# A change to a kernel

A Trainium2 kernel in raw Bass. Each change is traced through the code before it is run; then its result is given, and at the end why.

## The inputs

From the reference program:

~~~python
D_MODEL = 1024
BATCH = 1
SEQ = 1024
DEPTH = 1
DEC_BATCH = 1
DEC_SEQ = 256
PAST_LEN = 128
N_MEM = 256
EPS = 1e-6
HG_HEADS = 4
HG_DK = D_MODEL // 8
HG_DV = D_MODEL // 8
HG_WIDTH = HG_HEADS * HG_DV
HG_CHUNK = 64
DA_HEADS = 4
DA_DK = D_MODEL // 16
DA_DV = 2 * DA_DK
DA_WIDTH = DA_HEADS * DA_DV
Q_BLOCK = 128
MIX_WIDTH = HG_WIDTH + DA_WIDTH
IN_COLS = 3 * HG_HEADS * HG_DK + 2 * HG_HEADS * HG_DV + 2 * DA_HEADS * 2 * DA_DK + DA_HEADS * DA_DV
CA_HEADS = 4
CA_DH = D_MODEL // CA_HEADS
N_GROUPS = 4
EXP_PER_GROUP = 8
N_EXPERTS = N_GROUPS * EXP_PER_GROUP
TOP_K = 2
D_EXPERT = D_MODEL // 2
MOE_BLOCK = 128
kernel_name = 'hymba_hgrn2_diffattn_hmoe_encoder'
_drawn_inputs = setup_inputs
def setup_inputs(seed: int = 0) -> dict:
    key = jax.random.key(seed)
    ks = jax.random.split(key, 32)
    nrm = jax.random.normal
    f32 = jnp.float32
    def gain(k, shape):
        return 1.0 + 0.02 * nrm(k, shape, f32)
    return {
        'x_prompt': nrm(ks[0], (BATCH, SEQ, D_MODEL), f32),
        'x_sample': nrm(ks[1], (DEC_BATCH, DEC_SEQ, D_MODEL), f32),
        'mem_prompt': nrm(ks[2], (BATCH, N_MEM, D_MODEL), f32),
        'mem_sample': nrm(ks[3], (DEC_BATCH, N_MEM, D_MODEL), f32),
        'g_mix': gain(ks[4], (DEPTH, D_MODEL)),
        'w_in': nrm(ks[5], (DEPTH, D_MODEL, IN_COLS), f32) * D_MODEL ** -0.5,
        'hg_lb': 0.1 * nrm(ks[6], (DEPTH + 1, HG_HEADS * HG_DK), f32),
        'g_hg': gain(ks[7], (DEPTH, HG_HEADS * HG_DV)),
        'lam_q1': 0.1 * nrm(ks[8], (DEPTH, DA_DK), f32),
        'lam_k1': 0.1 * nrm(ks[9], (DEPTH, DA_DK), f32),
        'lam_q2': 0.1 * nrm(ks[10], (DEPTH, DA_DK), f32),
        'lam_k2': 0.1 * nrm(ks[11], (DEPTH, DA_DK), f32),
        'g_da': gain(ks[12], (DEPTH, DA_DV)),
        'w_out': nrm(ks[13], (DEPTH, MIX_WIDTH, D_MODEL), f32) * MIX_WIDTH ** -0.5,
        'g_ca': gain(ks[14], (DEPTH, D_MODEL)),
        'g_mem': gain(ks[15], (DEPTH, D_MODEL)),
        'w_cq': nrm(ks[16], (DEPTH, D_MODEL, D_MODEL), f32) * D_MODEL ** -0.5,
        'w_ckv': nrm(ks[17], (DEPTH, D_MODEL, 2 * D_MODEL), f32) * D_MODEL ** -0.5,
        'w_co': nrm(ks[18], (DEPTH, D_MODEL, D_MODEL), f32) * D_MODEL ** -0.5,
        'g_ffn': gain(ks[19], (DEPTH, D_MODEL)),
        'w_rg': nrm(ks[20], (DEPTH, D_MODEL, N_GROUPS), f32) * D_MODEL ** -0.5,
        'b_rg': 0.01 * nrm(ks[21], (DEPTH, N_GROUPS), f32),
        'w_re': nrm(ks[22], (DEPTH, D_MODEL, N_EXPERTS), f32) * D_MODEL ** -0.5,
        'b_re': 0.01 * nrm(ks[23], (DEPTH, N_EXPERTS), f32),
        'w_gate': nrm(ks[24], (DEPTH, N_EXPERTS, D_MODEL, D_EXPERT), f32) * D_MODEL ** -0.5,
        'w_up': nrm(ks[25], (DEPTH, N_EXPERTS, D_MODEL, D_EXPERT), f32) * D_MODEL ** -0.5,
        'w_down': nrm(ks[26], (DEPTH, N_EXPERTS, D_EXPERT, D_MODEL), f32) * D_EXPERT ** -0.5,
        'g_final': gain(ks[27], (D_MODEL,)),
    }
def setup_inputs(seed=0):
    import zlib
    import numpy as np
    out = dict(_drawn_inputs(seed))
    spreads = {}
    factors = {'hg_lb': 4.495,
     'g_hg': 3.741,
     'lam_k1': 5.238,
     'lam_q2': 5.681,
     'g_da': 3.013,
     'g_ca': 7.345,
     'g_mem': 6.88,
     'b_rg': 64.0,
     'b_re': 29.008,
     'g_final': 9.645,
     'g_ffn': 8.0}
    for name, (base, spread) in spreads.items():
        noise = np.random.default_rng([zlib.crc32(name.encode()), seed]).standard_normal(out[name].shape)
        drawn = base * np.exp(spread * noise) if base else spread * noise
        out[name] = __import__('jax').numpy.asarray(drawn.astype(out[name].dtype))
    for name, factor in factors.items():
        out[name] = (out[name] * factor).astype(out[name].dtype)
    return out
~~~

## The kernel

This version passes the check below. Parts that the changes do not touch are left out, as marked.

~~~python
import math
from contextlib import ExitStack
import concourse.bass as bass
from concourse import mybir
F32 = mybir.dt.float32
F32R = mybir.dt.float32r
I32 = mybir.dt.int32
U32 = mybir.dt.uint32
ALU = mybir.AluOpType
ACT = mybir.ActivationFunctionType
AX = mybir.AxisListType
ds = bass.ds
# ... lines 13 to 15 left out
SEQ_P, SEQ_S, N_MEM = 1024, 256, 256
# ... lines 17 to 28 left out
D_EXP = 512
# ... lines 30 to 42 left out
class Mem:
# ... lines 44 to 60 left out
    def sem(self, name):
        self.sems.append(self.nc.alloc_semaphore(f"{self.tag}_{name}"))
        return self.sems[-1]
# ... lines 64 to 83 left out
    at = 0
# ... lines 85 to 90 left out
        at = stop + 1
# ... lines 92 to 100 left out
BY_TOKEN = ("v", "g", "dv")
# ... lines 102 to 106 left out
def front(nc, tag, sources, gain, hg_lb, lam_vecs, ident, eps, lb, one_minus_lb, lb_minus_one, lam, weight, out,
# ... lines 108 to 116 left out
    first_step = [g * tiles for g in range(len(BY_TOKEN))]
    chunk_in_step = {first_step[g] + c: (g + 1) * chunks + c for g in range(len(BY_TOKEN) - 1) for c in range(chunks)}
# ... lines 119 to 121 left out
    out_rounds = {tiles: (0, 1), tiles + 1: (2, 3), tiles + 2: (4,), tiles + 3: (5, 6), tiles + 4: (7,)}
# ... lines 123 to 139 left out
    with Mem(nc, tag) as m:
# ... lines 141 to 157 left out
        raw = m.over("raw", at + 36864, [P, 2, 2, group_size])
# ... lines 159 to 187 left out
        first_raw_in = [m.sem(f"first_raw_in{u}") for u in range(2)]
        w_in, acc_read, stored, x_in, out_in, out_stored = (
            [m.sem(f"{name}{u}") for u in range(2)] for name in ("w_in", "acc_read", "stored", "x_in", "out_in", "out_stored"))
        (out_high_done, out_low_done, next_in, next_high_done, mem_stored, ones_done, where_done,
         where_i_done, high_done, low_done, mm_done, clamp_done, sig_done, one_done) = (m.sem(name) for name in (
# ... lines 193 to 195 left out
        (zero_done, ident_done, g_in, rstd_done, xn_done, turned, x_high_done, x_low_done, lb_in, lb_shifted, lb_exp_done,
         lb_done, vecs_in, prods_done, sums_done, lam_exp_done) = (m.sem(name) for name in (
             "zero_done", "ident_done", "g_in", "rstd_done", "xn_done", "turned", "x_high_done", "x_low_done",
             "lb_in", "lb_shifted", "lb_exp_done", "lb_done", "vecs_in", "prods_done", "sums_done", "lam_exp_done"))
        first_pair_in = m.sem("first_pair_in")
        pair_in = [m.sem(f"pair_in{u}") for u in range(2)]
        chunk_stored = [m.sem(f"chunk_stored{c}") for c in range(CHUNKS_OF_PAIR)]
        sums_in, sums_stored = ([m.sem(f"{s}{n}") for n in range(len(sum_chunks))] for s in ("sums_in", "sums_stored"))
        running_sums_done = m.sem("running_sums_done")
        lf_stored = [m.sem(f"lf_stored{u}") for u in range(3)]
        (s_raw_done, s_high_done, s_ready, t_done, slot_high_done, slot_ready, slot_used, p1_ready, p1_copied, c11_done, u4_done,
         sample_ready, sample_copied, u2_done, u3_done, c22_done, c12_done, c21_done, part_clamp_done, part_sig_done,
         part_done, lf_done) = (m.sem(name) for name in (
# ... lines 209 to 217 left out
        def chunk_raw(c):
            return first_raw[:, c % 2] if c in (2, 3) else raw[:, c % 2]
# ... lines 220 to 256 left out
        with nc.Block() as block:
            @block.sync
            def _(sp):
# ... lines 260 to 263 left out
                def load_chunk(c):
# ... lines 265 to 268 left out
                    done = first_raw_in if c in (2, 3) else w_in
# ... lines 270 to 384 left out
            def _(act):
# ... lines 386 to 412 left out
                def round_chunk(c):
# ... lines 414 to 416 left out
                    else:
                        act.wait_ge(w_in[c % 2], 16 * max(c // 2, 1))
                    if g >= 2:
                        act.wait_ge(mm_done, first_step[g - 1])
# ... lines 421 to 434 left out
                def round_out(r):
                    act.wait_ge(out_in[r % 2], 16 * (r // 2 + 1))
                    if r >= 2:
                        act.wait_ge(out_stored[r % 2], 32 * (r // 2))
                    act.activation(out_high[:, r % 2], out_raw[:, r % 2], ACT.Copy).then_inc(out_high_done, 1)
# ... lines 440 to 442 left out
                def round_slot(p, i):
# ... lines 444 to 447 left out
                    elif i == 0:
                        act.wait_ge(mm_done, first_step[2])
# ... lines 450 to 465 left out
                def sigmoid(p, c):
# ... lines 467 to 476 left out
                    if pairs[p][0] in GATES:
# ... lines 478 to 482 left out
                            act.wait_ge(lf_stored[g % 3], 16 * (g // 3))
                        for h, cols in heads_of(p, c):
                            done = act.activation(staged_lf[:, g % 3, cols], part[:, cols], ACT.Ln,
                                                  scale=one_minus_lb[:, h:h + 1], bias=lb[:, h:h + 1])
                        done.then_inc(lf_done, 1)
                find_rstd(0)
                round_chunk(0)
                round_x(0)
                find_rstd(1)
                round_chunk(1)
                round_chunk(2)
                round_x(1)
                round_chunk(3)
                find_rstd(2)
                for n in range(tiles):
                    if 2 * n + 3 < NT:
                        find_rstd(2 * n + 3)
                    if 2 * n + 2 < NT:
                        round_x(2 * n + 2)
                    if 2 * n + 4 < NT:
                        find_rstd(2 * n + 4)
                    copy_out(n)
                    if 2 * n + 3 < NT:
                        round_x(2 * n + 3)
                    if n in chunk_in_step:
                        round_chunk(chunk_in_step[n])
                act.wait_ge(lb_shifted, 1)
                act.activation(lb_e[:], lb_rows[:], ACT.Exp).then_inc(lb_exp_done, 1)
                act.wait_ge(sums_done, 1)
                act.activation(lam_e[:], lam_ps, ACT.Exp).then_inc(lam_exp_done, 1)
                for n, (g, kind, j) in enumerate(steps):
                    if n < tiles:
                        continue
                    if n in chunk_in_step:
                        round_chunk(chunk_in_step[n])
                    if first_mem < n <= first_mem + mem_tiles:
                        round_mem(n - first_mem - 1)
                    if first_mem <= n < first_mem + mem_tiles:
                        find_mem_rstd(n - first_mem)
                    if kind in SILUS:
                        wide_sigmoid(n)
                    else:
                        copy_out(n)
                    if n == first_step[2]:
                        round_s(S1)
                    if n == first_step[2] + 1:
                        for i in range(8):
                            round_slot(0, i)
                        round_s(S3)
                    if n == first_step[2] + 3:
                        round_s(S2)
                    if n == first_step[2] + 4:
                        round_s(S4)
                    for r in out_rounds.get(n, ()):
                        round_out(r)
                for p in range(len(pairs)):
                    copy_p1(p)
                    sigmoid(p - 1, 3)
                    sigmoid(p - 1, 4)
                    round_next(p, 0)
                    round_next(p, 1)
                    sigmoid(p, 0)
                    round_next(p, 2)
                    round_next(p, 3)
                    sigmoid(p, 1)
                    round_next(p, 4)
                    round_next(p, 5)
                    if p == last_pair:
                        act.wait_ge(next_in, 32)
                        act.wait_ge(slot_used, 8 * p + 3)
                        for i, (_, high_of, _) in enumerate(next_split):
                            act.activation(high_of[:], next_raw[:, i], ACT.Copy).then_inc(next_high_done, 1)
                    copy_sample(p)
                    round_next(p, 6)
                    sigmoid(p, 2)
                    round_next(p, 7)
            @block.vector
            def _(dve):
                dve.memset(one[:], 1.0).then_inc(one_done, 1)
                dve.memset(ones[:], 1.0)
                dve.wait_ge(g_in, 16)
                def scale(t):
                    dve.wait_ge(rstd_done, t + 1)
                    if t >= 2:
                        dve.wait_ge(turned, t - 1)
                    dve.scalar_tensor_tensor(xn[t % 2][:], x[t % 2][:], rstd[:, t:t + 1], g_row[:], ALU.mult,
                                             ALU.mult).then_inc(xn_done, 1)
                def scale_mem(j):
                    t = NT + j
                    if j == 0:
                        dve.wait_ge(g_in, 32)
                    dve.wait_ge(rstd_done, t + 1)
                    dve.scalar_tensor_tensor(xn[0][:], x[0][:], rstd[:, t:t + 1], g_row[:], ALU.mult,
# ... lines 576 to 601 left out
                def subtract_out(r):
                    dve.wait_ge(out_high_done, r + 1)
                    dve.tensor_tensor(out_low[:, r % 2], out_raw[:, r % 2], out_high[:, r % 2].bitcast(F32),
                                      ALU.subtract).then_inc(out_low_done, 1)
# ... lines 606 to 682 left out
                def finish(p, c):
# ... lines 684 to 689 left out
                    else:
                        for h, cols in heads_of(p, c):
                            done = dve.tensor_scalar(chunk_of[:, c, cols], sig[:, n % 3, cols], lb_minus_one[:, h:h + 1],
# ... lines 693 to 716 left out
                    for t in (2 * n + 2, 2 * n + 3):
                        if t + 1 < NT:
                            scale(t + 1)
                        if t < NT:
                            low_x(t)
                    if n in chunk_in_step:
                        subtract_chunk(chunk_in_step[n])
                dve.wait_ge(lb_in, 32)
                dve.tensor_tensor(lb_top[:], lb_rows[:, 0], lb_rows[:, 1], ALU.max)
                dve.wait_ge(vecs_in, 64)
                dve.tensor_tensor(prods[:], vecs[:, 0:2], vecs[:, 2:4], ALU.mult).then_inc(prods_done, 1)
                dve.drain()
                dve.tensor_tensor(lb_rows[:], lb_rows[:], lb_top[:].unsqueeze(1).to_broadcast([P, 2, HEADS]),
                                  ALU.subtract).then_inc(lb_shifted, 1)
                dve.wait_ge(lb_exp_done, 1)
                dve.tensor_tensor(lb_total[:], lb_e[:, 0], lb_e[:, 1], ALU.add)
                dve.drain()
                dve.reciprocal(lb_total[:], lb_total[:])
                dve.drain()
                dve.tensor_tensor(lb[:], lb_e[:, 0], lb_total[:], ALU.mult)
                dve.drain()
                dve.tensor_scalar(one_minus_lb[:], lb[:], -1.0, 1.0, ALU.mult, ALU.add)
                dve.tensor_scalar(lb_minus_one[:], lb[:], -1.0, None, ALU.add)
                dve.drain()
                dve.sem_inc(lb_done, 1)
                dve.wait_ge(lam_exp_done, 1)
                dve.tensor_tensor(lam[:], lam_e[:, 0:1], lam_e[:, 1:2], ALU.subtract)
                dve.drain()
                dve.tensor_scalar(lam[:], lam[:], LAM_INIT, None, ALU.add)
                for n, (g, kind, j) in enumerate(steps[:first_step[2]]):
                    if n < tiles:
                        continue
                    if n in chunk_in_step:
                        subtract_chunk(chunk_in_step[n])
                    if first_mem < n <= first_mem + mem_tiles:
                        low_mem(n - first_mem - 1)
                    if first_mem <= n < first_mem + mem_tiles:
                        scale_mem(n - first_mem)
                    wide_silu(n)
                    for r in out_rounds.get(n, ()):
                        subtract_out(r)
                dve.wait_ge(turned, NT + mem_tiles)
                for u in range(2):
                    dve.wait_ge(out_stored[u], 32 * (KC // 2))
                combine(S1, bottom[:, 0], bottom[:, 1], ALU.add)
                dve.wait_ge(mem_stored, 32 * mem_tiles)
                combine(S3, top[:, 0], bottom[:, 0], ALU.subtract)
                low_s(S1)
                prepare(0, 0, 1, 2, 3, 4, 5, 6, 7)
                low_s(S3)
                dve.wait_ge(where_i_done, 1)
                combine(S2, s[S1], top[:, 0], ALU.subtract)
                low_s(S2)
                dve.wait_ge(mm_done, NS - 1)
                combine(S4, top[:, 1], s[S2], ALU.subtract)
                low_s(S4)
                for p in range(len(pairs)):
                    now = sums_of_pair.get(p, ())
                    if now:
                        sum_to_here(now[0])
                    finish(p - 1, 3)
                    prepare(p + 1, 0)
                    finish(p - 1, 4)
                    prepare(p + 1, 1)
                    if now:
                        sum_to_here(now[1], (0,))
                    make_c11(p)
                    clamp(p, 0)
                    make_u2(p)
                    if now:
                        prepare(p + 1, 2)
                        sum_to_here(now[1], (1,))
                        for n in now[2:]:
                            sum_to_here(n)
                    make_u3(p)
                    make_c22_u4(p)
                    if not now:
                        prepare(p + 1, 2)
                    clamp(p, 1)
# ... lines 796 to 812 left out
            def _(pe):
# ... lines 814 to 840 left out
                def by_column(i, into, tokens, first=True, last=True):
                    for k in range(HK):
                        done = product3(pe, into, (slot[:, i, 0, k], slot[:, i, 1, k]), (tokens[:, 0, k], tokens[:, 1, k]),
# ... lines 844 to 924 left out
            def _(pool):
# ... lines 926 to 956 left out
                for n, (g, kind, j) in enumerate(steps):
# ... lines 958 to 965 left out
                    for r in out_rounds.get(n, ()):
# ... lines 967 to 981 left out
                for p in range(last_pair):
                    now = sums_of_pair.get(p, ())
# ... lines 984 to 996 left out
def hgrn(nc, tag, q_t, gates_t, v_rows, ident, o_fwd, o_bwd, weight, high, low, out_t, early_split, first_x, first_x_in,
# ... lines 998 to 1013 left out
    with Mem(nc, tag) as m:
# ... lines 1015 to 1033 left out
        raw, w_high, w_low = zip(*early_split)
# ... lines 1035 to 1037 left out
        w_in, w_stored = ([m.sem(f"{s}{u}") for u in range(2)] for s in ("w_in", "w_stored"))
        w_high_done, w_low_done, acc_ready, staged_done, later_in = (
            m.sem(s) for s in ("w_high_done", "w_low_done", "acc_ready", "staged_done", "later_in"))
        x_in, v_in = ([[m.sem(f"{s}{u}{d}") for d in range(2)] for u in range(2)] for s in ("x_in", "v_in"))
        o_stored = [m.sem(f"o_stored{u}") for u in range(2)]
        (zeros_done, levels_zeroed, diff_done, decay_done, base_done, scores_ready,
         level_scores_done, s_done, kt_done, o_ready, o_done, state_done) = (
            m.sem(s) for s in (
# ... lines 1046 to 1057 left out
        with nc.Block() as block:
            @block.sync
            def _(sp):
# ... lines 1061 to 1074 left out
                def load_weight(p):
                    if p >= 4:
                        sp.wait_ge(w_low_done, p - 3)
                    sp.dma_start(raw[p % 2][:], weight[:, p * P:(p + 1) * P]
                                 .rearrange("(k p) n -> p k n", p=P)).then_inc(w_in[p % 2], 16)
# ... lines 1080 to 1117 left out
            def _(act):
# ... lines 1119 to 1150 left out
                def round_weight(p):
                    act.wait_ge(w_in[p % 2], 16 * (p // 2))
                    if p >= 2:
                        act.wait_ge(acc_ready, p - 1)
                    act.activation(w_high[p % 2][:], raw[p % 2][:], ACT.Copy).then_inc(w_high_done, 1)
# ... lines 1156 to 1182 left out
            def _(dve):
# ... lines 1184 to 1234 left out
                def carry(i, u):
# ... lines 1236 to 1238 left out
                    else:
                        for h in range(HEADS):
                            cols = slice(h * P, (h + 1) * P)
                            done = dve.scalar_tensor_tensor(state[:, u, cols], state[:, u, cols],
                                                            whole[:, u, h:h + 1], st_ps[:, cols],
                                                            ALU.mult, ALU.add)
                    done.then_inc(state_done, 1)
                def split_low(p):
                    dve.wait_ge(w_high_done, p - 1)
                    dve.tensor_tensor(w_low[p % 2][:], raw[p % 2][:], w_high[p % 2][:].bitcast(F32),
# ... lines 1249 to 1274 left out
            def _(pe):
                pe.sem_inc(scores_ready, PRIME)
                pe.sem_inc(o_ready, PRIME)
                def scores(i, u):
# ... lines 1279 to 1286 left out
                    for h in range(HEADS):
                        cols = slice(h * P, (h + 1) * P)
                        pe.transpose(kt_ps[:, cols], k_dec[:, u, n_lev + 1, cols], ident[:])
                    def block(into, j, h, s_at, t_at, size):
                        rows, cols = (slice(h * P + at, h * P + at + size) for at in (s_at, t_at))
                        return pe.matmul(into[s_at:s_at + size, cols], k_dec[:, u, j, rows], q_dec[:, u, j, cols],
# ... lines 1293 to 1306 left out
                def output(i, u):
# ... lines 1308 to 1313 left out
                    for h in range(HEADS):
                        cols = slice(h * P, (h + 1) * P)
                        pe.matmul(st_ps[:, cols], k_tok[:, cols], v[:, u, i % 2, cols], start=True, stop=True)
                    pe.wait_ge(s_done, n + 1)
                    for h in range(HEADS):
                        cols = slice(h * P, (h + 1) * P)
                        pe.matmul(o_ps[:, cols], q_dec[:, u, n_lev + 1, cols], state[:, u, cols],
                                  start=True, stop=False)
                        done = pe.matmul(o_ps[:, cols], s_t[:, cols], v[:, u, i % 2, cols], start=False, stop=True)
# ... lines 1323 to 1343 left out
def attend_mix_query(nc, tag, dq_t, dk_t, dv_rows, g_da, lam, out_split, o_fwd, o_bwd, g_rows, mix, x_rows, g_hg, x1_out,
# ... lines 1345 to 1356 left out
    with Mem(nc, tag) as m:
# ... lines 1358 to 1368 left out
        at, end = {}, 0
# ... lines 1370 to 1422 left out
        kq_in = [None] + [m.sem(f"kq_in{h}") for h in range(1, HEADS)]
        stored, s_stored, x_stored, q_stored, heads_in, da_in, x_in, co_in, q_in = (
            [m.sem(f"{s}{u}") for u in range(2)] for s in (
                "stored", "s_stored", "x_stored", "q_stored", "heads_in", "da_in", "x_in", "co_in", "q_in"))
        (v_in, da_gain_in, s_qkv_in, where_done, bias_done, scores_ready, score_read, prob_done, attn_done,
         attn_t_ready, attn_t_done, o_ready, da_rstd_done, o_done, out_in) = (m.sem(s) for s in (
# ... lines 1429 to 1431 left out
        (s_bias_done, s_scores_ready, s_score_read, s_prob_done, s_attn_done, s_attn_t_ready, s_attn_t_done, s_o_ready,
         s_rstd_done, s_o_done) = (m.sem(s) for s in (
             "s_bias_done", "s_scores_ready", "s_score_read", "s_prob_done", "s_attn_done", "s_attn_t_ready",
             "s_attn_t_done", "s_o_ready", "s_rstd_done", "s_o_done"))
        (gain_in, ss_done, rstd_done, mixed_done, mt_ready, m_high_done, m_low_done, out_ready, x1_half_done, x1_done,
         next_rstd_done, xn_done, xt_ready, xt_high_done, xt_low_done) = (m.sem(s) for s in (
             "gain_in", "ss_done", "rstd_done", "mixed_done", "mt_ready", "m_high_done", "m_low_done", "out_ready",
             "x1_half_done", "x1_done", "next_rstd_done", "xn_done", "xt_ready", "xt_high_done", "xt_low_done"))
        q_high_done, q_low_done, q_ready, last_group_ready, staged_done, co_high_done, co_low_done = (
            m.sem(s) for s in ("q_high_done", "q_low_done", "q_ready", "last_group_ready", "staged_done", "co_high_done",
                               "co_low_done"))
        by_k = lambda t: t.rearrange("p (k t) -> p k t", k=KC)
        with nc.Block() as block:
# ... lines 1445 to 1519 left out
            def _(pool):
# ... lines 1521 to 1539 left out
                for cols in (first_cols, other_cols):
                    pool.iota(where[:, cols], [[-1, cols.stop - cols.start]], base=SEQ_P - P - cols.start,
# ... lines 1542 to 1569 left out
            def _(dve):
# ... lines 1571 to 1676 left out
                def residual(t, half):
                    cols = slice(half * 512, (half + 1) * 512)
# ... lines 1679 to 1681 left out
                    done = dve.tensor_tensor(x[:, t % 2, cols], out_ps[:, cols], x[:, t % 2, cols], ALU.add)
# ... lines 1683 to 1754 left out
            def _(act):
# ... lines 1756 to 1870 left out
                for part, cols in enumerate((first_cols, other_cols)):
                    act.wait_ge(where_done, part + 1)
                    act.activation(bias[:, 0, cols], where[:, cols], ACT.Abs, scale=slopes[0]).then_inc(bias_done, 1)
# ... lines 1874 to 1935 left out
            def _(pe):
# ... lines 1937 to 1995 left out
                def mixed_transposes(t, half):
# ... lines 1997 to 2004 left out
                    for k in range(KC // 2):
                        cols = slice((half * KC // 2 + k) * P, (half * KC // 2 + k + 1) * P)
                        last = pe.transpose(mt_ps[:, k * P:(k + 1) * P], mixed[:, u, cols], ident[:])
                    last.then_inc(mt_ready, 1)
                def product(t, half):
                    u, cols = t % 2, slice(half * 512, (half + 1) * 512)
# ... lines 2011 to 2018 left out
                    for k in range(KC):
                        last = product3(pe, out_ps[:, cols], (m_high[:, u, k], m_low[:, u, k]),
                                        (w_high[:, k, cols], w_low[:, k, cols]), k == 0, k == KC - 1)
# ... lines 2022 to 2086 left out
def cross_and_experts(nc, tag, q_t, q_landed, q, kv_t, keys, prompt_keys_in, early_values, prompt_values_in, x1_rows, co_high, co_low, co_at, ident, eps, x2_rows, g_ffn, w_rg, b_rg, w_re, b_re,
# ... lines 2088 to 2097 left out
    WORDS = KC * D_EXP
    with Mem(nc, tag) as m:
        raw_gate, raw_up, raw_down = (m.sb(f"raw_{s}", [P, WORDS]) for s in ("gate", "up", "down"))
        keys_at = m.next_address()
        low_up = m.sb("low_up", [P, WORDS], F32R)
# ... lines 2103 to 2119 left out
        before, ones = m.sb("before", [P, P]), m.sb("ones", [P, P])
# ... lines 2121 to 2148 left out
        prob_t = raw_up[:, 2 * D:3 * D].rearrange("p (c t) -> p c t", t=P)
        junk = raw_up[:, 3 * D:4 * D]
        prob = raw_down[:, 2 * D:4 * D].rearrange("p (u d) -> p u d", u=2)
        flat_high, flat_low = (t[:].rearrange("p k n -> p (k n)") for t in (co_high, co_low))
        flat_v = v[:].rearrange("p k n -> p (k n)")
        low_down = m.over("low_down", v_at, [P, WORDS], F32R)
        raw = {"gate": raw_gate, "up": raw_up, "down": raw_down}
        w_high = {"gate": flat_high[:, 0:WORDS], "up": flat_high[:, WORDS:], "down": flat_low[:, 0:WORDS]}
        w_low = {"gate": flat_low[:, WORDS:], "up": low_up[:], "down": low_down[:]}
        width = {"gate": D_EXP, "up": D_EXP, "down": D}
        side = lambda n: int(isinstance(n, int) and n == 1)
        rows_at, x_high, x_low = (lambda n, t=t: t[:, side(n)] for t in (xn, o_high, o_low))
        y = x2[:, 0]
        flat_xt = xt[:].rearrange("p k t -> p (k t)")
        sig, hidden = flat_xt[:, 0:D_EXP], flat_xt[:, D_EXP:]
        ht = m.over("ht", g_at, [P, 2 * D_EXP], F32R)
        ht_high, ht_low = ht[:, 0:D_EXP], ht[:, D_EXP:]
        row_hot = flat_v[:, 0:NA * P].rearrange("p (a s) -> p a s", a=NA)
        block_hot = flat_v[:, NA * P:NA * (P + N_EXP)].rearrange("p (a e) -> p a e", a=NA)
        over_hot = flat_v[:, NA * (P + N_EXP):NA * (P + N_EXP + NO)].rearrange("p (a b) -> p a b", a=NA)
        logit_ps, rank_ps, count_ps, over_ps = (pt_ps[:, at:at + n] for at, n in (
            (0, NL), (512, N_EXP), (576, N_EXP), (640, NO)))
        table_ps = ot_ps[:, 512:512 + N_EXP]
        values_ps = (ot_ps, out_ps, out_ps, pt_ps)
        xt_ps, y_ps, ht_ps, gate_ps, up_ps = score_ps, out_ps, pt_ps[:, 0:512], ot_ps[:, 0:512], ot_ps[:, 512:]
        q_in, x1_in, stored, h_stored = ([m.sem(f"{s}{u}") for u in range(2)] for s in (
            "q_in", "x1_in", "stored", "h_stored"))
        keys_in, v_in = (prompt_keys_in, m.sem("keys_in")), (prompt_values_in, m.sem("v_in"))
        (route_in, router_done, out_half_ready, x2_half_done, gain_in, v_ready, v_done, scores_ready, top_done, exp_done, prob_done, pt_ready,
         pt_done, ot_ready, high_done, low_done, out_ready, x2_done, rstd_done, xn_done, nt_ready, nt_done,
         logit_ready, logit_done, both_done, shift_done, gate_exp_done, rank_ready, rank_done, cleared, tables,
         hot_done, table_ready, count_ready, slot_done, layout_done, over_done, over_ready, over_slot_done) = (m.sem(s) for s in (
             "route_in", "router_done", "out_half_ready", "x2_half_done", "gain_in", "v_ready", "v_done", "scores_ready", "top_done", "exp_done",
             "prob_done", "pt_ready", "pt_done", "ot_ready", "high_done", "low_done", "out_ready", "x2_done",
             "rstd_done", "xn_done", "nt_ready", "nt_done", "logit_ready", "logit_done", "both_done", "shift_done",
             "gate_exp_done", "rank_ready", "rank_done", "cleared", "tables", "hot_done", "table_ready",
             "count_ready", "slot_done", "layout_done", "over_done", "over_ready", "over_slot_done"))
        kinds = ("gate", "up", "down")
        w_in = {s: [m.sem(f"w_in_{s}{half}") for half in range(2)] for s in kinds}
        w_high_done, w_low_done, w_used = (
            {s: m.sem(f"{what}_{s}") for s in kinds} for what in ("w_high_done", "w_low_done", "w_used"))
        row_in, y_stored = [m.sem(f"row_in{u}") for u in range(2)], m.sem("y_stored")
        (one_done, token_done, result_done, xt_ready, x_high_done, x_low_done, clamp_done, sig_done, silu_done,
         hidden_done, ht_ready, ht_high_done, ht_low_done, y_done) = (m.sem(s) for s in (
             "one_done", "token_done", "result_done", "xt_ready", "x_high_done", "x_low_done", "clamp_done",
             "sig_done", "silu_done", "hidden_done", "ht_ready", "ht_high_done", "ht_low_done", "y_done"))
        y_in = [m.sem(f"y_in{t}") for t in range(NT)]
        x2_in, sum_done, end_rstd_done, end_done, end_stored = (m.sem(s) for s in (
            "x2_in", "sum_done", "end_rstd_done", "end_done", "end_stored"))
        x2_kept = [raw[s][:, at * D:(at + 1) * D] for s in ("up", "down", "gate") for at in range(4)]
        y_kept = [m.over("y_kept", co_at, [P, 16, D]), m.over("y_kept_rest", keys_at, [P, 4, D])]
        mixed_tiles = (1, 3, 5, 7)
        mixed_ps = (ot_ps, out_ps, score_ps, pt_ps)
        sum_of = lambda t: mixed_ps[mixed_tiles.index(t)][:] if t in mixed_tiles else x2_kept[t]
        diag_done, mixed_ready = m.sem("diag_done"), m.sem("mixed_ready")
        y_of = lambda t, c: y_kept[0][:, 2 * t + c] if t < 8 else y_kept[1][:, 2 * t + c - 16]
        def group_of(n):
            return int(n >= NT_P)
        def last_of(eng, before):
            return eng.value_load(last_block[0:1, before:before + 1], min_val=N_EXP - 1 - before,
                                  max_val=MAX_BLOCKS - 1 - before)
        def skewed(eng, *parts, after={}, done=(layout_done,)):
            lead_max = max(lead for lead, _ in parts)
            def step(n, lead_left=None):
                for lead, part in parts:
                    if (lead_left is None or lead <= lead_left) and not (isinstance(n, int) and n + lead < 0):
                        part(n + lead, lead == lead_left)
            for n in range(-lead_max, 0):
                step(n)
                if n in after:
                    after[n]()
            step(0)
            step(1)
            for s in done:
                eng.wait_ge(s, 1)
            first_of_tail = last_of(eng, lead_max - 1)
            with eng.Fori(2, first_of_tail) as n:
# ... lines 2226 to 2231 left out
        def halves(s):
            return ((half, slice(half * WORDS // 2, (half + 1) * WORDS // 2)) for half in range(2))
        with nc.Block() as block:
            @block.sync
            def _(sp):
                def load_memory(tile, first_row, done):
                    for k in range(0, KC, 4):
                        sp.dma_start(tile[:, k:k + 4],
                                     kv_t[first_row + k * P:first_row + (k + 4) * P, N_MEM:NM]
                                     .rearrange("(k p) t -> p k t", p=P)).then_inc(done, 16)
                def load_rest():
                    sp.wait_ge(q_landed, 16)
                    load_memory(late_values, D, v_in[1])
                    load_memory(keys[:, :, N_MEM:NM], 0, keys_in[1])
                    one_row = lambda t, n: t.rearrange("(a n) -> a n", a=1).to_broadcast([P, n])
                    with nc.allow_non_contiguous_dma(reason="short rows of router weights, one row for all partitions"):
                        sp.dma_start(g[:], one_row(g_ffn, D)).then_inc(route_in, 16)
                        sp.dma_start(w_r[:, :, 0:N_GROUPS],
                                     w_rg.rearrange("(k p) n -> p k n", p=P)).then_inc(route_in, 16)
                        sp.dma_start(w_r[:, :, N_GROUPS:],
                                     w_re.rearrange("(k p) n -> p k n", p=P)).then_inc(route_in, 16)
                        sp.dma_start(g_col[:], g_ffn.rearrange("(k p) -> p k", p=P)).then_inc(route_in, 16)
                        sp.dma_start(bias[:, 0:N_GROUPS], one_row(b_rg, N_GROUPS)).then_inc(route_in, 16)
                        sp.dma_start(bias[:, N_GROUPS:], one_row(b_re, N_EXP)).then_inc(route_in, 16)
                        sp.dma_start(gain[:], one_row(g_final, D)).then_inc(gain_in, 16)
                def load_q(i, u):
                    if i == 0:
                        return
                    sp.wait_ge(scores_ready, free(2 * i + u))
                    sp.dma_start(q[:, u], q_t[:, ds(i * (2 * P) + u * P, P)]
                                 .rearrange("(k p) t -> p k t", p=P)).then_inc(q_in[u], 16)
                def load_x1(i, u):
                    sp.wait_ge(x2_done, free(2 * i + u))
                    sp.dma_start(x1[:, u], x1_rows[ds(i * (2 * P) + u * P, P), :]).then_inc(x1_in[u], 16)
                skewed_pairs(sp, NT // 2, (3, load_x1), (7, load_q), looped=0,
                             worked_in={-7: load_rest})
                def load(s, weight):
                    depth = WORDS // width[s] * P
                    def part(n, final):
                        e = n if isinstance(n, int) else sp.value_load(expert_i[0:1, ds(n, 1)], min_val=0,
                                                                       max_val=N_EXP - 1)
                        rows_of_e = weight[ds(e * depth, depth), :].rearrange("(p k) n -> p (k n)", p=P)
                        into, at = ("gate", n + 1) if final and s == "down" else (s, n)
                        for half, cols in halves(s):
                            sp.wait_ge(w_low_done[into], 2 * at + half + 1)
                            sp.dma_start(raw[into][:, cols], rows_of_e[:, cols]).then_inc(w_in[into][half], 16)
                    return part
                load_gate, load_up, load_down_of = load("gate", w_gate), load("up", w_up), load("down", w_down)
                def is_first(n):
                    return isinstance(n, int) and n == 0
                def load_down(n, final):
                    if not is_first(n):
                        load_down_of(n, final)
                def first_up(n, final):
                    if is_first(n):
                        sp.wait_ge(scores_ready, ready(LAST))
                        sp.wait_ge(pt_ready, ready(LAST))
                        load_down_of(0, False)
                        sp.wait_ge(ot_ready, NT)
                        sp.wait_ge(x2_done, ready(LAST))
                        sp.wait_ge(rstd_done, NT)
                    load_up(n, final)
                sp.wait_ge(v_ready, NM // P)
                last = skewed(sp, (1, first_up), (0, load_down), (2, load_gate))
                for u in range(2):
                    sp.wait_ge(stored[u], 16 * (NT // 2))
                for at, (s, uses) in enumerate((("up", last + 1), ("down", last), ("gate", last + 2))):
                    tiles = min(4, NT - 4 * at)
                    sp.wait_ge(w_low_done[s], uses * 2 + PRIME)
                    sp.dma_start(raw[s][:, 0:tiles * D].rearrange("p (t d) -> p t d", d=D),
                                 x2_rows[4 * at * P:(4 * at + tiles) * P, :].rearrange("(t p) d -> p t d", p=P)
                                 ).then_inc(x2_in, 16)
                sp.wait_ge(w_used["gate"], last * 2 + 4 + PRIME)
                sp.wait_ge(y_stored, last * 16 + 16)
                for t in range(NT):
                    for c in range(2):
                        sp.dma_start(y_of(t, c), y_rows[c * T + t * P:c * T + (t + 1) * P, :]).then_inc(y_in[t], 16)
                for t in range(NT):
                    sp.wait_ge(end_done, t + 1)
                    sp.dma_start(rows_of(outputs, t // 2, t % 2), y_of(t, 0)).then_inc(end_stored, 16)
                sp.wait_ge(end_stored, 16 * NT)
            @block.gpsimd
            def _(pool):
                pool.memset(one[:], 1.0).then_inc(one_done, 1)
# ... lines 2316 to 2373 left out
            def _(act):
# ... lines 2375 to 2393 left out
                    act.drain()
                    act.activation(rstd[:, n:n + 1], rstd[:, n:n + 1], ACT.Exp, scale=-0.5).then_inc(rstd_done, 1)
                def round_out(i, u):
                    n = 2 * i + u
                    act.wait_ge(ot_ready, n + 1)
                    act.wait_ge(out_ready, free(n))
                    act.activation(o_high[:, u].rearrange("p k t -> p (k t)"), ot_ps[:], ACT.Copy).then_inc(high_done, 1)
                def copy_prob(i, u):
                    n = 2 * i + u
                    act.wait_ge(pt_ready, ready(n))
                    act.wait_ge(ot_ready, n)
                    act.activation(prob_t.rearrange("p c t -> p (c t)"), pt_ps[:], ACT.Copy).then_inc(pt_done, 1)
                def copy_xt(i, u):
                    n = 2 * i + u
                    act.wait_ge(nt_ready, n + 1)
                    act.wait_ge(logit_ready, n)
                    act.activation(flat_xt, pt_ps[:], ACT.Copy).then_inc(nt_done, 1)
                def exps(i, u):
                    n = 2 * i + u
                    act.wait_ge(top_done, n + 1)
                    act.wait_ge(pt_ready, free(n))
                    for h in range(HEADS):
                        cols = slice(h * N_MEM, (h + 1) * N_MEM)
                        done = act.activation(prob[:, u, cols], score_ps[:, cols], ACT.Exp, scale=CA_SCALE,
                                              bias=top[:, u, h:h + 1], accum_out=total[:, u, h:h + 1])
                    done.then_inc(exp_done, 1)
                def gate_exps(i, u):
                    n = 2 * i + u
                    act.wait_ge(shift_done, n + 1)
                    act.activation(g_exp[:], logits[:, 0:N_GROUPS], ACT.Exp, bias=g_neg[:, 0:1], accum_out=g_sum[:, 0:1])
                    act.activation(e_exp[:], e_diff[:], ACT.Exp).then_inc(gate_exp_done, 1)
                skewed_pairs(act, NT // 2, (2, find_rstd), (3, round_out), (2, copy_xt), (4, copy_prob), (5, exps),
                             (3, first_squares), (2, gate_exps), looped=0,
                             worked_in={-4: lambda: copy_values(0, 2), -3: lambda: copy_values(2, 3),
                                        -2: lambda: copy_values(3, 4)})
                def round_weight(s):
                    def part(n, final=False):
                        for half, cols in halves(s):
                            act.wait_ge(w_in[s][half], n * 16 + 16)
                            act.wait_ge(w_used[s], free(2 * n + half))
                            act.activation(w_high[s][:, cols], raw[s][:, cols], ACT.Copy).then_inc(w_high_done[s], 1)
                    return part
                round_gate, round_up, round_down_of = (round_weight(s) for s in kinds)
                def round_gate_later(n, final):
                    if not (isinstance(n, int) and n == 0):
                        round_gate(n)
                def round_up_later(n, final):
                    if not (isinstance(n, int) and n == 0):
                        round_up(n)
                def round_down(n, final):
                    if not final:
                        round_down_of(n)
                def round_last_down(n, final):
                    if final:
                        round_gate(n + 1)
                def round_hidden(n, final):
                    act.wait_ge(ht_ready, ready(n))
                    act.activation(ht_high, ht_ps, ACT.Copy).then_inc(ht_high_done, 1)
                def sigmoid(n, final):
                    act.wait_ge(clamp_done, n + 1)
                    act.activation(sig, sig, ACT.Exp, scale=-1.0)
                    act.drain()
                    act.activation(sig, sig, ACT.Ln, bias=one[:, 0:1])
                    act.drain()
                    act.activation(sig, sig, ACT.Exp, scale=-1.0).then_inc(sig_done, 1)
                def round_x(n, final):
                    act.wait_ge(xt_ready, ready(n))
                    if not isinstance(n, int) or n >= 2:
                        act.wait_ge(w_used["up"], 2 * n + PRIME)
                    act.activation(x_high(n).rearrange("p k t -> p (k t)"), xt_ps[:], ACT.Copy).then_inc(x_high_done, 1)
                def copy_y(n, final):
                    if final:
                        act.wait_ge(w_used["gate"], ready(2 * n + 3))
                    else:
                        act.wait_ge(w_used["down"], ready(2 * n + 1))
                    if isinstance(n, int) and n == 0:
                        for u in range(2):
                            act.wait_ge(stored[u], 16 * (NT // 2))
# ... lines 2472 to 2495 left out
            def _(dve):
                dve.sem_inc(x2_done, PRIME)
                for s in kinds:
# ... lines 2499 to 2631 left out
                def split_weight_low(s):
                    def part(n, which=(0, 1)):
                        for half, cols in halves(s):
# ... lines 2635 to 2637 left out
                            dve.tensor_tensor(w_low[s][:, cols], raw[s][:, cols], w_high[s][:, cols].bitcast(F32),
# ... lines 2639 to 2676 left out
                split_gate, split_up, split_down_of = (split_weight_low(s) for s in kinds)
# ... lines 2678 to 2766 left out
            def _(pe):
# ... lines 2768 to 2888 left out
                def product_of(s, n, out, lhs, chunks, cols_of=0):
                    wide = cols_of or width[s]
                    banks = [slice(at, at + 512) for at in range(0, wide, 512)]
                    for half in range(2):
                        pe.wait_ge(w_low_done[s], ready(2 * n + half))
                        for k in range(half * chunks // 2, (half + 1) * chunks // 2):
                            for bank in banks:
                                cols = slice(k * wide + bank.start, k * wide + bank.stop)
                                last = product3(pe, out[:, bank], lhs(k), (w_high[s][:, cols], w_low[s][:, cols]),
# ... lines 2898 to 2948 left out
def encoder(nc, x_prompt, x_sample, mem_prompt, mem_sample, g_mix, w_in, hg_lb, g_hg, lam_q1, lam_k1, lam_q2,
# ... lines 2950 to 2965 left out
    with Mem(nc, "kept") as kept:
# ... lines 2967 to 2972 left out
        dk_landed, o_landed = kept.sem("dk_landed"), kept.sem("o_landed")
        with Mem(nc, "mem") as m:
# ... lines 2975 to 2979 left out
            first_x_in = [m.sem(f"first_x_in{u}") for u in range(2)]
            mem_in = m.sem("mem_in")
# ... lines 2982 to 2987 left out
            front(nc, "front", x_rows, g_mix[0], hg_lb, (lam_q1[0], lam_q2[0], lam_k1[0], lam_k2[0]), ident, eps, lb,
                  one_minus_lb, lb_minus_one, lam, w_in[0],
# ... lines 2990 to 2995 left out
        with Mem(nc, "w") as m:
# ... lines 2997 to 3002 left out
            q_landed, keys_in, values_in = m.sem("q_landed"), m.sem("keys_in"), m.sem("values_in")
# ... lines 3004 to 3010 left out
_INS = ["x_prompt", "x_sample", "mem_prompt", "mem_sample", "g_mix", "w_in", "hg_lb", "g_hg", "lam_q1", "lam_k1",
# ... lines 3012 to 3032 left out
~~~

## The check

Each version is built for the chip and then run in the instruction-level simulator with its race detector on. The run must end, and the outputs must be finite and agree with the reference within bounds. A version can fail by a data race, a semaphore race, a deadlock, NaN or inf, wrong values, a read of memory that it has not written, or a refusal by the build. The simulator fills memory that was never written with NaN and refuses most reads of bytes that still belong to an earlier tile.

## Change 1, to the kernel above

~~~diff
--- before.py
+++ after.py
@@ -2184,7 +2184,7 @@
              "gate_exp_done", "rank_ready", "rank_done", "cleared", "tables", "hot_done", "table_ready",
              "count_ready", "slot_done", "layout_done", "over_done", "over_ready", "over_slot_done"))
         kinds = ("gate", "up", "down")
-        w_in = {s: [m.sem(f"w_in_{s}{half}") for half in range(2)] for s in kinds}
+        w_in = {s: [[m.sem(f"w_in_{s}{half}{part}") for part in range(2)] for half in range(2)] for s in kinds}
         w_high_done, w_low_done, w_used = (
             {s: m.sem(f"{what}_{s}") for s in kinds} for what in ("w_high_done", "w_low_done", "w_used"))
         row_in, y_stored = [m.sem(f"row_in{u}") for u in range(2)], m.sem("y_stored")
@@ -2274,7 +2274,10 @@
                         into, at = ("gate", n + 1) if final and s == "down" else (s, n)
                         for half, cols in halves(s):
                             sp.wait_ge(w_low_done[into], 2 * at + half + 1)
-                            sp.dma_start(raw[into][:, cols], rows_of_e[:, cols]).then_inc(w_in[into][half], 16)
+                            for quarter in range(2):
+                                at = cols.start + quarter * WORDS // 4
+                                sp.dma_start(raw[into][:, at:at + WORDS // 4],
+                                             rows_of_e[:, at:at + WORDS // 4]).then_inc(w_in[into][half][quarter], 16)
                     return part
                 load_gate, load_up, load_down_of = load("gate", w_gate), load("up", w_up), load("down", w_down)
                 def is_first(n):
@@ -2429,7 +2432,8 @@
                 def round_weight(s):
                     def part(n, final=False):
                         for half, cols in halves(s):
-                            act.wait_ge(w_in[s][half], n * 16 + 16)
+                            for quarter in range(2):
+                                act.wait_ge(w_in[s][half][quarter], n * 16 + 16)
                             act.wait_ge(w_used[s], free(2 * n + half))
                             act.activation(w_high[s][:, cols], raw[s][:, cols], ACT.Copy).then_inc(w_high_done[s], 1)
                     return part
~~~

### Trace

1. The hunks in order.
- Hunk 1: `w_in[s][half]` becomes a pair `w_in[s][half][part]`, so 12 semaphores replace 6.
- Hunk 2: in `load.part`, each half load of `raw[into]` becomes two DMAs of `WORDS // 4` columns, each with its own semaphore. The inner loop assigns to the name `at`.
- Hunk 3: `round_weight.part` waits on both quarter semaphores before the Copy into `w_high[s]`.

2. Shapes. `rows_of_e` is `weight[ds(e * depth, depth), :]` viewed as `p (k n)`. For gate and up, width 512 and D 1024 rows give 1024 * 512 / 128 = 4096 words per partition. For down, 512 * 1024 / 128 = 4096. So `WORDS = KC * D_EXP` = 4096 with KC = 8. `halves` gives 0:2048 and 2048:4096. Python reads `quarter * WORDS // 4` as `(quarter * 4096) // 4`, which is 0 or 1024. The quarters are 0:1024, 1024:2048, 2048:3072 and 3072:4096, an exact cover in bounds. Each DMA is a plain fp32 copy from SP over 128 partitions with 4 KiB runs, which is legal.

3. Arrival counts. Each `w_in[into][half][quarter]` gains 16 per load, as the single semaphore did, and ACT waits for `n * 16 + 16` on both. The Trainium skill, page "DMA: Bandwidth & Descriptors", states that two DMAs in flight on one semaphore can fill each other's count. Giving each quarter its own semaphore avoids this within one load. The final down load goes into `w_in["gate"]` with `at = n + 1`, and `round_last_down` meets it through `round_gate(n + 1)`, so those counts agree.

4. Semaphore budget. Six more are allocated. The chip has 256 per core. The named ones in this function come to about 8 + 2 + 39 + 12 + 9 + 3 + 14 + 10 + 5 + 2 = 104, plus those held by `kept` and `w`. How `Mem` frees them is left out. The printed total is below the 256 on the core, of which some are reserved.

5. The name `at`. Before the loop: `into, at = ("gate", n + 1) if final and s == "down" else (s, n)`. The wait at the top of every half reads it: `sp.wait_ge(w_low_done[into], 2 * at + half + 1)`. The new line `at = cols.start + quarter * WORDS // 4` sits in the same function `part`, so it rebinds the same local. Does half 1 see the expert index or a column offset?
- half 0: `at = n`, the wait is `2n + 1`, which is correct. Then quarter 0 sets `at = 0` and quarter 1 sets `at = 1024`.
- half 1: `at = 1024`, the wait is `2 * 1024 + 1 + 1 = 2050`. The original value was `2n + 2`.
This holds for every call, whatever n is, including the register n of the `Fori` trips and the final tail.

6. First call. In `skewed(sp, (1, first_up), (0, load_down), (2, load_gate))`, `lead_max = 2`. At n = -2, `first_up` gets -1 and `load_down` gets -2, and both are skipped. `load_gate(0, ...)` runs. SP waits for `w_low_done["gate"] >= 1`, issues gate columns 0:1024 and 1024:2048, then waits for `w_low_done["gate"] >= 2050`.

7. Can 2050 be reached? The increments of `w_low_done` in `split_weight_low` are left out. The printed waits show the scale: `uses * 2 + PRIME`, and `ready(2 * n + half)` in `product_of`, which is two per block plus a priming. With T = 1280 tokens and top-2 routing there are 2560 assignments in blocks of 128 over 32 experts, at most about 52 blocks, so the count ends near 110. Progress stops much earlier than that. ACT's gate rounding for half 1 waits on `w_in["gate"][1][0] >= 16`, which only the DMA behind the blocked wait increments. The up and down loads come later on the same SP stream and are never issued. The count stays near `PRIME + 1`, and SP never moves on.

8. Could the build refuse the immediate 2050? The Trainium skill does not say what range a semaphore wait value may take. The printed code has waits in the hundreds, such as `last * 16 + 16`, which reaches several hundred as a register value. Nothing printed points to a refusal, so this stays a minor possibility.

9. Is there a race before the stall? The half 0 gate DMAs keep their original guard `w_low_done["gate"] >= 1` and write the same columns 0:2048 as before. ACT reads them only after both quarter semaphores reach 16. The larger wait on half 1 only delays the load, so no access loses its ordering.

10. Weighing. The split, shapes and arrival counts are sound. The rebinding of `at` makes SP wait for 2050 on `w_low_done["gate"]` at its first expert load on every schedule, and ACT, DVE and PE then wait on data that is never fetched. A refusal of the wait value at build time ranks well below this. The forecast is a deadlock.

Verdict before the run: it deadlocks (chance of passing: 2 in 100).

### Result

The version deadlocked.

~~~text
DeadlockException: Deadlock detected!
simulate(): machine quiescent with 8 timeline(s) still parked — deadlock:
  Core 0: DVE waits for ACT, ACT waits for SP, SP waits for DVE.
  The program has branches, so an instruction said to be still to come may never run.
  Core 0: DVE is stuck at I-14510 (TensorTensor, kernel.py:2642): cross_w_high_done_gate (Sem166) is 1 and must be >= 2. ACT I-13335 (Activation, kernel.py:2438) would add 1, but comes 1 instruction after I-13334, where ACT is stuck; 10 more instructions would add to it.
  Core 0: ACT is stuck at I-13334 (EventSemaphore, just before kernel.py:2438): cross_w_in_gate10 (Sem156) is 0 and must be >= 16. SP I-12409 (DMACopy, kernel.py:2279) would add 16, but SP is stuck at it; 5 more instructions would add to it.
  Core 0: SP is stuck at I-12409 (DMACopy, kernel.py:2279): cross_w_low_done_gate (Sem169) is 3 and must be >= 2050. DVE I-14510 (TensorTensor, kernel.py:2642) would add 1, but DVE is stuck at it; 10 more instructions would add to it.
  Core 0: PE is stuck at I-16144 (EventSemaphore, just before kernel.py:65): cross_x_low_done (Sem183) is 0 and must be >= 1. DVE I-14512 (TensorTensor, kernel.py:2671) would add 1, but comes 1 instruction after I-14510, where DVE is stuck; 4 more instructions would add to it.
  Core 0: PL is stuck at I-12881 (RegisterMove, just before kernel.py:2349): cross_xt_ready (Sem181) is 3 and must be >= 4. PE I-16179 (Matmult, kernel.py:2922) would add 1, bu
~~~

## Trying a fix

Steps 5 to 7 of the trace already found this fault. SP's line gives cross_w_low_done_gate at 3 against 2050, which is 2 * 1024 + 1 + 1, and cross_w_in_gate10 at 0 is the half 1 load behind it. The repair must keep the block count in `at` and give the column offset its own name.

~~~diff
--- before.py
+++ after.py
@@ -2276,7 +2276,7 @@
                             sp.wait_ge(w_low_done[into], 2 * at + half + 1)
                             for quarter in range(2):
-                                at = cols.start + quarter * WORDS // 4
-                                sp.dma_start(raw[into][:, at:at + WORDS // 4],
-                                             rows_of_e[:, at:at + WORDS // 4]).then_inc(w_in[into][half][quarter], 16)
+                                start = cols.start + quarter * WORDS // 4
+                                sp.dma_start(raw[into][:, start:start + WORDS // 4],
+                                             rows_of_e[:, start:start + WORDS // 4]).then_inc(w_in[into][half][quarter], 16)
                     return part
                 load_gate, load_up, load_down_of = load("gate", w_gate), load("up", w_up), load("down", w_down)
~~~

With `start` as a separate name, half 1 waits for `2 * at + 2` again, the original guard, and the quarters cover each half once. Each quarter semaphore receives 16 per load, matching ACT's `n * 16 + 16` on both. The remaining risk is a left-out line that indexes `w_in[s][half]` as one semaphore, or the six added semaphores; the build succeeded with both, so neither weighs much. Chance of passing: 93 in 100.

The patched version passed the check.

The run confirms that the separate name `start` cures the deadlock, and that the quarter loads and their arrival counts hold through the full run, though not on a chip. The split, its semaphores and the original half guards all stay, with no order added and nothing given up.

## Why change 1 failed

The rule comes from Python: a name assigned in an inner loop belongs to the enclosing function and keeps its last value on the next outer trip. Before the change `part` bound `at` once, ahead of the loop over halves, so both guards read the block count. A chip would hang too: the Trainium skill, page "Debugging Trainium Hangs", names unsatisfiable semaphore waits as a cause of hangs.

The trace in hindsight. The forecast was right. Step 5 decided it by following the rebound name; steps 6 and 7 placed the stall at the first gate load.

Step 7 rested on left-out lines: the increments in `split_weight_low`, `PRIME` and the block limit. The reported value 3 fits its `PRIME + 1` if `PRIME` is 2, which is likely but not printed. Step 4 rested on the unseen freeing in `Mem`.

The failing run settles steps 4 and 8: the build accepted the six extra semaphores and the large wait value. The passing run of the patched version bears out steps 2 and 3, whose cover and arrival counts the deadlock had left untested beyond the first half load.

To carry over. When a change adds an inner loop with a new assignment, check whether the name is already bound in the same function and read again on the next outer trip or after the loop. If it feeds a semaphore wait value, compute that value at that later read and compare it with what the semaphore can reach.
